# A change to a kernel

A Trainium2 kernel in raw Bass. Each change is traced through the code before it is run; then its result is given, and at the end why.

## The inputs

From the reference program:

~~~python
D_MODEL = 1024
BATCH = 1
SEQ = 1024
DEPTH = 1
DEC_BATCH = 8
DEC_SEQ = 4
PAST_LEN = 512
PAGE_SIZE = 128
CONV_W = D_MODEL // 4
POOL_W = D_MODEL // 4
N_HEADS = 8
HEAD_DIM = (D_MODEL - CONV_W - POOL_W) // N_HEADS
NSA_W = N_HEADS * HEAD_DIM
KV_HEADS = 2
GQA_GROUP = N_HEADS // KV_HEADS
KV_W = KV_HEADS * HEAD_DIM
CONV_WIDTH = 31
CONV_BUF = CONV_WIDTH - 1
POOL_WINDOWS = (2, 4, 8, 16)
POOL_GROUP_W = POOL_W // len(POOL_WINDOWS)
POOL_BUF = max(POOL_WINDOWS) - 1
CMP_STRIDE = 16
CMP_BLOCK = 2 * CMP_STRIDE
SLC_BLOCK = 64
SLC_TOPK = 16
WINDOW = 512
Q_BLOCK = 128
NUM_BUCKETS = 32
MAX_DISTANCE = 128
D_FF = -(-(8 * D_MODEL) // (3 * 256)) * 256
EPS = 1e-6
NEG = -1e30
FORCE = 1e4
OFF_POOL = 2 * CONV_W
OFF_Q = OFF_POOL + POOL_W
OFF_KV = OFF_Q + NSA_W
OFF_GATE = OFF_KV + 6 * KV_W
IN_W = OFF_GATE + 3 * N_HEADS
kernel_name = 'hybrid_conv_pool_nsa_decoder_step'
~~~

The reference program's inputs, by name, type and shape:

~~~text
x_prompt: float32 [1, 1024, 1024]
x_sample: float32 [8, 4, 1024]
cache_cmp_kv: float32 [1, 40, 128, 2, 2, 64]
cache_slc_kv: float32 [1, 40, 128, 2, 2, 64]
cache_win_kv: float32 [1, 8, 512, 2, 2, 64]
state_conv: float32 [1, 8, 30, 256]
state_pool: float32 [1, 8, 15, 256]
page_table: int32 [8, 4]
rel_bias: float32 [32, 8]
norm1: float32 [1, 1024]
w_in: float32 [1, 1024, 2072]
conv_dw: float32 [1, 31, 256]
conv_b: float32 [1, 256]
conv_ln_g: float32 [1, 256]
conv_ln_b: float32 [1, 256]
pool_w: float32 [1, 4, 64, 64]
pool_scale: float32 [1, 256]
cmp_pe_k: float32 [1, 32, 64]
cmp_wk: float32 [1, 32, 64, 64]
cmp_pe_v: float32 [1, 32, 64]
cmp_wv: float32 [1, 32, 64, 64]
w_out: float32 [1, 1024, 1024]
norm2: float32 [1, 1024]
w_gu: float32 [1, 1024, 5632]
w_down: float32 [1, 2816, 1024]
final_norm: float32 [1024]
~~~

## The kernel

This version passes the check below. Parts that the changes do not touch are left out, as marked.

~~~python
import math
from contextlib import ExitStack
import numpy as np
import concourse.bass as bass
from concourse import mybir
F32 = mybir.dt.float32
F32R = mybir.dt.float32r
I32 = mybir.dt.int32
ALU = mybir.AluOpType
ACT = mybir.ActivationFunctionType
AX = mybir.AxisListType.X
P = 128
D = 1024
T = 1024
NB, NS = 8, 4
TS = NB * NS
TT = T + TS
NT = T // P
KD = D // P
PAST, PAGE = 512, 128
NPG = PAST // PAGE
CONV_W, POOL_W, NH, HD, KVH = 256, 256, 8, 64, 2
GQ = NH // KVH
CW, CB = 31, 30
PB = 15
WINS = (2, 4, 8, 16)
STRIDE, CBLK, WINDOW = 16, 32, 512
# ... lines 28 to 30 left out
KF = DFF // P
# ... lines 32 to 34 left out
KVC = 6 * KVH * HD
KVG = KVC + 3 * NH
IN_W = OFF_KV + KVG
NCH = TT // 3
GE, UE = CB + NS, PB + NS
GLU_L = CB + T + NB * GE
U_L = PB + T + NB * UE
Y_L = GLU_L - CB
FT = 2
NF = KF // FT
NLOOP = (NF - 3) // 2
WB = KD
WGU, WDN = 2 * FT, KD
DLO, DHI = -160, 256
ND = DHI - DLO + 1
BAND = 3 * P
C_ID, C_OH, C_MN, C_MW, C_MC = 0, 128, 416, 480, 484
C_GM, C_VA, C_IW, C_FX, C_SEL, C_END = 612, 636, 637, 639, 669, 925
CMPN = 15
KC_L = NB * PAST + TT
KC_N = KC_L // STRIDE - 1
# ... lines 56 to 82 left out
        for G in range(2):
# ... lines 84 to 101 left out
SJOBS = [(G, br) for G in range(2) for br in range(3)]
# ... lines 103 to 125 left out
    places, last, at = [], [0] * 4, 0
# ... lines 127 to 137 left out
ZTILES = [CONV_W, 0, CONV_W + P, P, OFF_POOL, OFF_POOL + P]
NZ = len(ZTILES) + GQ
# ... lines 140 to 149 left out
            keys += [("P", j, k) for k in range(len(s_groups(j)))]
# ... lines 151 to 157 left out
PUNIT = {k: n for n, k in enumerate([k for k in UNIT if k[0] in "Pt"])}
KUNIT = {k: n for n, k in enumerate([k for k in UNIT if k[0] == "kp"])}
NPT = 3
def build(nc, A, out):
    ctx = ExitStack()
    with ctx:
        def sem(name):
            return ctx.enter_context(nc.semaphore(name))
        def sb(name, shape, at=ctx, dt=F32):
# ... lines 167 to 171 left out
        bank = [t[:, 512 * k:512 * k + 512] for t in (psA, psB, psC, psD) for k in range(2)]
        scores = [psA, psB]
        cpk = sb("cpk", [P, C_END])
        avg = sb("avg", [P, P])
        featT = sb("featT", [P, KD, TT])
        gB = sb("gB", [P, D])
# ... lines 178 to 180 left out
        stat, ms, rstd = small[:, 2:11], small[:, 11:20], small[:, 20:29]
# ... lines 182 to 194 left out
        ctab = sb("ctab", [P, NH, CMPN], mid)
        stab = sb("stab", [P, 320], mid)
# ... lines 197 to 202 left out
        wring = ring[:, 0:3 * D].rearrange("p (s k n) -> p s k n", s=3, k=KD)
        xring = ring[:, 3 * D:5 * D].rearrange("p (s n) -> p s n", s=2)
        ysq = ring[:, 0:2 * TT].rearrange("p (c t) -> p c t", c=2)
        ystd = ring[:, 2 * TT:3 * TT]
        yc = ring[:, 3 * TT:5 * TT].rearrange("p (c t) -> p c t", c=2)
        kvw = sb("kvw", [P, KD, KVG], early)
        dT = sb("dT", [P, 2, TT], early)
        poolbd = sb("poolbd", [P, 2, P], early)
        ybuf = sb("ybuf", [P, 2, GLU_L], early)
        glu = sb("glu", [P, 2, GLU_L], early)
        uex = sb("uex", [P, 2, U_L], early)
# ... lines 214 to 219 stand in the diff
        sqjunk = pl[:, 1, 0:D]
        dflat = dT[:, :, :].rearrange("p c t -> p (c t)")
        rbias, rbias4 = dflat[0:33, 0:NH], dflat[:, 16:16 + NH]
        fvec = dflat[0:NH, 64:64 + BAND]
        tsel = dflat[:, 448:576]
        distt = dflat[0:33, 576:576 + ND + BAND]
        lastT = stin[0:32, :, :]
# ... lines 227 to 264 left out
        fH = sb("fH", [P, KD, TT], dt=F32R)
        fL = sb("fL", [P, KD, TT], dt=F32R)
        wraw = sb("wraw", [P, 2, KD, P])
        wH = sb("wH", [P, 2, KD, P], dt=F32R)
        wL = sb("wL", [P, 2, KD, P], dt=F32R)
# ... lines 270 to 272 left out
        backT = sb("backT", [P, 2, TT], back0)
        xn2 = sb("xn2", [P, 2, D], back0)
        back0.close()
        aH = sb("aH", [P, 2, FT, TT], dt=F32R)
        aL = sb("aL", [P, 2, FT, TT], dt=F32R)
        yT = featT
        yo = [xflat for xflat in (hid[:, :, :].rearrange("p a b -> p (a b)")[:, 0:D],
                                  wraw[:, 0].rearrange("p k n -> p (k n)"))]
        aH_sq = yT[:, 0, 0:D]
# ... lines 282 to 288 stand in the diff
            "dve pool pairsum pool_used pool_d conv_done mean_mm yc_done sq2_done var_mm std_done inv_done norm_done "
            "mix_done pool_mm newcols_done last_turn last_ev stores pzero "
            "late_zero turn_fill turn_drain page_in0 page_in1 page_in2 page_in3 cmpw_in0 cmpw_in1 cmpw_in2 cmpw_used cmp_mm pos_done cmp_ev posr_in "
            "gate_mm gate_ev qbd_done score_mm score_in exp_done probT_used keys_used out_done rec_done scaled o_ev "
            "x2_in mixH_done mixL_done raw_in0 raw_in1 wH_done wL_done unit_mm back_ev back_turn x_add "
            "sq3 ms3 rstd3 xn3 turn3 evac3a evac3d silu_done hid_done aH_done aL_done y_add gain2_in gain3_in "
# ... lines 295 to 298 left out
        chunks = [(NCH * n, NCH) for n in range(3)]
        lnchunks = [(0, 512), (512, 512), (T, TS)]
        POOL_BANKS = ((0, 1, 2), (3, 6, 7))
        def smp(t, L, ext, lo, n):
            return t[:, L:].rearrange("p (b g) -> p b g", g=ext)[:, :, lo:lo + n]
# ... lines 304 to 313 left out
        def ffn_order(eng, gu, dn):
# ... lines 315 to 324 left out
            dn(f, at)
            gu(f + 2, at + WDN)
            dn(f + 1, at + WDN + WGU)
# ... lines 328 to 339 stand in the diff
                return sp.dma_start(dst[0:n, :], src)
            w_in = A["w_in"][0].rearrange("(k p) n -> p k n", p=P)
            def load_z(m):
                slot, q = wring[:, m % 3], m - len(ZTILES)
                if m >= 3:
                    sp.wait_ge(s["z_mm"], m - 2)
                if q < 0:
                    sp.dma_start(slot, w_in[:, :, ZTILES[m]:ZTILES[m] + P]).then_inc(s[f"w_in{m % 3}"], 32)
                else:
# ... lines 349 to 361 stand in the diff
                for t, name in ((convb, "conv_b"), (lng, "conv_ln_g"), (lnb, "conv_ln_b"), (pscale, "pool_scale")):
                    sp.dma_start(t, A[name][0].rearrange("(c p) -> p c", p=P)).then_inc(s["chan_in"], 16)
# ... lines 364 to 372 stand in the diff
                r = slice(HD * (g % 2), HD * (g % 2) + HD)
                sp.dma_start(poolbd[r, g // 2, r], A["pool_w"][0, g]).then_inc(s["poolw_in"], 16)
            sp.dma_start(tri[:, :], A["c_tri"]).then_inc(s["tri_in"], 16)
            sp.wait_ge(s["fvec_out"], 16)
            band = bass.AP(tensor=scratch, offset=P - 1, ap=[[BAND - 1, P], [P * BAND, NH], [1, 2 * P]])
            sp.dma_start(btab[:, :, :], band).then_inc(s["btab_in"], 16)
            sp.dma_start(posr[:, 0, 0:HD], A["cmp_pe_k"][0]).then_inc(s["posr_in"], 16)
            sp.dma_start(posr[:, 0, HD:P], A["cmp_pe_k"][0]).then_inc(s["posr_in"], 16)
            sp.dma_start(posr[:, 1, 0:HD], A["cmp_pe_v"][0]).then_inc(s["posr_in"], 16)
            sp.dma_start(posr[:, 1, HD:P], A["cmp_pe_v"][0]).then_inc(s["posr_in"], 16)
# ... lines 383 to 406 left out
            def load_pages(pj):
                G, br = pj // 2, 1 + pj % 2
# ... lines 409 to 433 left out
            for m in range(KD):
                if m == 2:
                    sp.wait_ge(s["o_ev"], NT)
                    for i in range(NT + 1):
                        load_x(xt[:, i, :], i).then_inc(s["x2_in"], 16)
                    sp.dma_start(gB[:, :], A["norm2"].to_broadcast([P, D])).then_inc(s["gain2_in"], 16)
# ... lines 440 to 458 left out
            sp.wait_ge(s["xn3"], NT + 1)
            sp.dma_start(gB[:, :], A["final_norm"][None, :].to_broadcast([P, D])).then_inc(s["gain3_in"], 16)
            for i in range(NT + 1):
                sp.wait_ge(s["y_done"], i + 1)
                n = tile_rows(i)
                dst = out["y_prompt"][0, P * i:P * i + P, :] if i < NT else out["y_sample"].rearrange("b t d -> (b t) d")
                sp.dma_start(dst, yo[i % 2][0:n, :]).then_inc(s[f"y_out{i % 2}"], 16)
# ... lines 466 to 469 left out
        @block.tensor
        def _(pe):
# ... lines 472 to 511 stand in the diff
                    if p < 4:
# ... lines 513 to 523 stand in the diff
                    for c in range(2):
                        turn_tile(bank[6][0:30, P * c:P * c + P], glu[:, c, T:CB + T], P)
                        turn_tile(bank[6][0:15, 256 + P * c:256 + P * c + P], uex[:, c, T:PB + T], P)
                    for c in range(2):
                        turn_tile(bank[7][0:TS, P * c:P * c + P], newcols[:, c, :], P)
                        mm = turn_tile(bank[7][0:TS, 256 + P * c:256 + P * c + P], newcols[:, 2 + c, :], P)
                    mm.then_inc(s["last_turn"], 1)
            nturn = [0]
            def turn(key, parts, first=None):
# ... lines 533 to 537 left out
                for at, n, srcap in parts:
                    m = srcap.free_size()
                    mm = turn_tile(bank[4 + u % 2][0:m, at:at + n], srcap, n)
                mm.then_inc(s["turn_fill"], 1)
            pe.wait_ge(s["kvw_in"], 16)
            pe.wait_ge(s["zc_done"], NZ - 4)
            hk = KVG // 2
            def channel_mean(src, done):
                for n, (at, w) in enumerate(lnchunks):
                    for c in range(2):
                        mm = pe.matmul(bank[4 + n][:, 0:w], avg[:, :], src(c, at, w), start=(c == 0), stop=(c == 1))
                mm.then_inc(s[done], 1)
# ... lines 550 to 553 left out
            for i in range(NT + 1):
# ... lines 555 to 557 left out
                for hf in range(2):
                    for k in range(KD):
                        mm = pe.matmul(bank[2 * (i % 2) + hf][0:n, 0:hk], featT[:, k, P * i:P * i + n],
                                       kvw[:, k, hk * hf:hk * hf + hk], start=(k == 0), stop=(k == KD - 1))
                mm.then_inc(s["kv_mm"], 1)
# ... lines 563 to 577 left out
            for c in range(2):
                for n, (at, w) in enumerate(chunks):
                    mm = pe.matmul(bank[POOL_BANKS[c][n]][:, 0:w], poolbd[:, c, :], dT[:, c, at:at + w], start=True, stop=True)
# ... lines 581 to 593 left out
            for kv in range(2):
                srcT = cvT if kv else ckT
                for l in range(CBLK):
# ... lines 597 to 599 left out
                    mm = pe.matmul(bank[kv][:, 0:KC_N], cmpw[:, q % 3, l % 8, :],
# ... lines 601 to 614 left out
            def score(j):
# ... lines 616 to 621 left out
                else:
                    pj = 2 * i + br - 1
                    pe.wait_ge(s[f"page_in{pj}"], 256 if br == 1 else 64)
                    for b in range(5):
                        if b < 4:
                            turn(("kp", j, b), [(P * x, P, page_slot(pj, b)[:, x, 0:P]) for x in range(NPG)])
                        if b >= 1:
# ... lines 629 to 633 left out
                            mm = pe.matmul(sc[r, PAST:PAST + TS], qbd[:, i, r], knewT[:, br - 1, :], start=True, stop=True)
                mm.then_inc(s["score_mm"], 1)
            def values(j, k):
# ... lines 637 to 641 left out
                if br == 0:
                    mm = pe.matmul(o[:, 0:P], pt[:, 0:P], vctok[:, 1 + i, :], start=True, stop=True)
                else:
                    for b in range(4):
                        r = slice(32 * b, 32 * b + 32)
                        ob = o[r, P * br:P * br + P]
                        if k == 0:
                            slot = page_slot(2 * i + br - 1, b)
                            for x in range(NPG):
                                mm = pe.matmul(ob, pt[:, P * x + 32 * b:P * x + 32 * b + 32], slot[:, x, P:2 * P],
                                               start=(x == 0), stop=False)
                        else:
                            c = 256 * br + P
                            mm = pe.matmul(ob, pt[0:TS, 32 * b:32 * b + 32], kvtok[0:TS, NT, c:c + P],
# ... lines 656 to 676 left out
            def p_score(n, r):
# ... lines 678 to 682 left out
                for c in range(0, w, 512):
                    mm = pe.matmul(sc[:, c:min(w, c + 512)], qT[gp, r, P * i:P * i + P], keys[:, c:min(w, c + 512)],
                                   start=True, stop=True)
                mm.then_inc(s["score_mm"], 1)
            def p_values(n, x):
# ... lines 688 to 698 left out
                mm = pe.matmul(bank[6 + i % 2][HD * g:HD * g + HD, :], v, probT[PUNIT[("t", n, x)] % NPT][0:m, :],
                               start=(x == 0 and br == 1), stop=(br == 0))
                mm.then_inc(s["probT_used"], 1)
            for scored, tiles in steps():
                if scored:
                    p_score(*scored)
                for n, x in tiles:
                    if x == 0:
                        pe.wait_ge(s["scaled"], GQ * (n + 1))
                    c, m = g_tiles(n)[x]
                    turn(("t", n, x), [(P * r, P, prob(n, r)[:, c:c + m]) for r in range(GQ)])
                    if pend:
# ... lines 711 to 726 stand in the diff
                    if u >= 2:
                        pe.wait_ge(s["x_add"], u - 1)
                    for x in range(3):
                        i = 3 * q + x
                        n = tile_rows(i)
                        mm = turn_tile(bank[6 + q0[0] % 2][0:n, P * x:P * x + P], srcT[:, P * i:P * i + n], P)
                    q0[0] += 1
                    mm.then_inc(s["back_turn"], 1)
            q0 = [0]
            pe.wait_ge(s["exp_done"], NSJ + GQ * NG)
            for m in range(KD + 1):
                if m < KD:
                    unit(m, m % 2, KD, fH, fL, lambda n: pe.wait_ge(s["back_ev"], m - 1) if m >= 2 and n == 0 else None,
                         lambda n, k: pe.wait_ge(s["mixL_done"], k + 1) if m == n == 0 else None)
# ... lines 741 to 750 stand in the diff
                    else:
                        free = lambda n: pe.wait_ge(s["hid_done"], F * 3 + (n - 2)) if x == 3 else before(f, 7, n)
                    unit(w + x, x % 2, KD, fH, fL, free)
            def before(f, m, n):
                if isinstance(f, int) and f == 0:
                    return
                if isinstance(f, int) and f == 1:
# ... lines 758 to 760 left out
            def dn(f, w):
                last = not isinstance(f, int) or f < NF - 1
                pe.wait_ge(s["aL_done"], (f + 1) * (3 * FT))
                par = dn_par[0] % 2
                dn_par[0] += 1
                for m in range(KD):
                    if m >= 2 or not last:
                        D_ = f * KD + (m - 2)
                        free = lambda n: pe.wait_ge(s["y_add"], D_ * 3 + (n + 2))
                    else:
# ... lines 771 to 800 stand in the diff
                    continue
                sc_.wait_ge(s["z_mm"], m + 1)
                if m == 2:
                    sc_.wait_ge(s["glu_done"], 1)
                for n, (at, w) in enumerate(chunks):
# ... lines 806 to 817 left out
                if m == 8:
                    sc_.wait_ge(s["last_turn"], 1)
                    sc_.wait_ge(s["state_turn"], 1)
                    sc_.copy(lastT[0:30, 0, :], bank[6][0:30, 0:256])
                    sc_.copy(lastT[0:15, 1, :], bank[6][0:15, 256:512])
                    sc_.copy(lastT[:, 2:4, :], bank[7][0:TS, :].rearrange("p (k n) -> p k n", k=2)).then_inc(s["last_ev"], 1)
# ... lines 824 to 979 left out
            for k in range(KD):
                if k == 4:
                    sc_.wait_ge(s["o_ev"], NT)
                sc_.copy(fH[:, k, :], featT[:, k, :]).then_inc(s["mixH_done"], 1)
            for m in range(KD):
                if m >= 1:
                    round_w(m + 1, (m + 1) % 2, KD)
                sc_.wait_ge(s["unit_mm"], m + 1)
                if m >= 2:
                    sc_.wait_ge(s["back_turn"], 3 * (m - 1))
                for n, (at, w) in enumerate(chunks):
                    op = sc_.copy(backT[:, m % 2, at:at + w], bank[3 * (m % 2) + n][:, 0:w])
# ... lines 992 to 995 left out
            for i in range(NT + 1):
                n = tile_rows(i)
                if i + 2 <= NT:
                    square(1, i + 2)
# ... lines 1000 to 1006 stand in the diff
                gu_par[0] += 1
                for x in range(2 * FT):
                    F = f * FT + x // 2
                    nxt_dn = x == 2 * FT - 1 and not (isinstance(f, int) and f == 0)
                    round_w(w + (x + 1), (x + 1) % 2, FT if nxt_dn else KD)
                    sc_.wait_ge(s["unit_mm"], w + (x + 1))
                    for n in range(3):
# ... lines 1014 to 1017 left out
                        else:
                            sc_.wait_ge(s["hid_done"], F * 3 + (n + 1))
                            at, cw = chunks[n]
                            sc_.copy(aH[:, par, x // 2, at:at + cw], hid[:, n, :]).then_inc(s["aH_done"], 1)
# ... lines 1022 to 1035 left out
        def _(dve):
# ... lines 1037 to 1039 left out
                op.then_inc(s["dve"], 1)
                dve.wait_ge(s["dve"], chain[0])
            dve.memset(mhalf, -0.5)
# ... lines 1043 to 1072 stand in the diff
                        dve.wait_ge(s[sq_], base + i + 1)
                        dve.tensor_scalar(ms[0:n, i:i + 1], stat[0:n, i:i + 1], 1.0 / D, EPS, ALU.mult, ALU.add
                                          ).then_inc(s[ms_], 1)
                    if i >= 2 and filled:
                        p, n1 = i - 2, tile_rows(i - 2)
                        dve.wait_ge(s[filled], p + 1)
                        if callable(evd):
# ... lines 1080 to 1086 stand in the diff
                        if i == 0:
                            dve.wait_ge(s[gain], 16)
# ... lines 1089 to 1096 stand in the diff
                for n, (at, w) in enumerate(chunks):
                    for lo, hi, dst in ext_cols(glu, c, at, w, CB, GE, CB):
                        a, b = bank[3 + n][:, lo:hi], sig[:, at + lo:at + hi]
                        if lo:
                            a, b = (v.rearrange("p (b t) -> p b t", t=NS) for v in (a, b))
                        op = dve.tensor_tensor(dst, a, b, ALU.mult)
                op.then_inc(s["glu_done"], 1)
            dve.wait_ge(s["glu_done"], 2)
            dve.wait_ge(s["chan_in"], 96)
            dve.wait_ge(s["pzero"], 1)
            dve.wait_ge(s["turn_x"], NT + 1)
# ... lines 1108 to 1227 left out
            def rest_w(w, par, nk):
                dve.wait_ge(s["wH_done"], w + 1)
                dve.tensor_tensor(wL[:, par, 0:nk, :], wraw[:, par, 0:nk, :], wH[:, par, 0:nk, :].bitcast(F32), ALU.subtract
                                  ).then_inc(s["wL_done"], 1)
# ... lines 1232 to 1242 left out
            def add_back(u0, m, par):
                cols = slice(P * m, P * m + P)
                for q in range(3):
                    dve.wait_ge(s["back_turn"], u0 + q + 1)
                    b = bank[6 + (u0 + q) % 2].rearrange("p (x n) -> p x n", n=P)
                    k = 3 if q < 2 else 2
                    x = xt[:, 3 * q:3 * q + k, cols]
                    op = dve.tensor_tensor(x, x, b[:, 0:k], ALU.add)
                    if q == 2:
                        op = dve.tensor_tensor(xt[0:TS, NT, cols], xt[0:TS, NT, cols], b[0:TS, 2], ALU.add)
                    op.then_inc(s["x_add"], 1)
# ... lines 1254 to 1258 left out
            for m in range(KD + 1):
# ... lines 1260 to 1262 left out
                if m >= 1:
                    add_back(3 * (m - 1), m - 1, 0)
            dve.wait_ge(s["x_add"], 3 * KD)
            def rest_norm(i):
                n = tile_rows(i)
# ... lines 1268 to 1274 stand in the diff
                 "gain2_in", 0, lambda i: dve.wait_ge(s["turn3"], i - 1) if i >= 2 else None)
            def gu(f, w):
                par = gu_par[0] % 2
                gu_par[0] += 1
                for x in range(2 * FT):
                    F = f * FT + x // 2
                    nxt_dn = x == 2 * FT - 1 and not (isinstance(f, int) and f == 0)
# ... lines 1282 to 1284 left out
                    dve.wait_ge(s["unit_mm"], w + (x + 1))
                    for y in range(4):
# ... lines 1287 to 1290 left out
                        if y >= 1:
                            n = y - 1
                            at, cw = chunks[n]
                            dve.wait_ge(s["aH_done"], F * 3 + (n + 1))
                            dve.tensor_tensor(aL[:, par, x // 2, at:at + cw], hid[:, n, :],
                                              aH[:, par, x // 2, at:at + cw].bitcast(F32), ALU.subtract).then_inc(s["aL_done"], 1)
            def dn(f, w):
                for m in range(KD):
                    if m < KD - 1:
                        rest_w(w + (m + 1), (m + 1) % 2, FT)
                    elif not isinstance(f, int) or f < NF - 3 + 1:
# ... lines 1302 to 1316 stand in the diff
                 lambda i: dve.wait_ge(s[f"y_out{i % 2}"], 16 * (i // 2)) if i >= 2 else None)
        @block.gpsimd
        def _(pool):
            nst = [0]
            def store(dst, src_):
                nst[0] += 1
                pool.dma_start(dst, src_).then_inc(s["stores"], 16)
            for c in range(2):
                pool.memset(glu[:, c, 0:CB], 0.0)
                pool.memset(uex[:, c, 0:PB], 0.0)
            pool.memset(poolbd[:, :, :], 0.0).then_inc(s["pzero"], 1)
            pool.memset(tsel, 0.0).then_inc(s["pool"], 1)
            pool.wait_ge(s["table_in"], 96)
            pool.wait_ge(s["pool"], 1)
            ts = tsel.rearrange("p (b h t) -> p b h t", b=4, h=NH)
            for t in range(NS):
                r = slice(32 * t, 32 * t + 32)
# ... lines 1334 to 1348 stand in the diff
            pool.wait_ge(s["zc_done"], 2)
            pool.wait_ge(s["state_ev"], 2)
            pool.wait_ge(s["glu_done"], 2)
            step = [1]
            for c in range(2):
                for k, src_ in ((c, smp(glu[:, c, :], CB + T, GE, CB, NS)), (2 + c, smp(uex[:, c, :], PB + T, UE, PB, NS))):
                    op = pool.tensor_copy(newcols[:, k, :].rearrange("p (b t) -> p b t", t=NS), src_)
# ... lines 1356 to 1361 left out
            for c in range(2):
# ... lines 1363 to 1366 left out
                if c == 0:
                    pool.tensor_tensor(b[hi, 3:], a[hi, 3:], a[hi, 1:-2], ALU.add).then_inc(s["pairsum"], 1)
                    pool.wait_ge(s["last_ev"], 1)
                    pool.dma_start(out["new_conv_prompt"], lastT[0:CB, 0, :]).then_inc(s["last_out"], 16)
                    pool.dma_start(out["new_pool_prompt"], lastT[0:PB, 1, :]).then_inc(s["last_out"], 16)
                    for b_ in range(NB):
                        r = slice(NS * b_, NS * b_ + NS)
                        pool.dma_start(out["new_conv_sample"][b_, CB - NS:], lastT[r, 2, :]).then_inc(s["last_out"], 16)
                        pool.dma_start(out["new_pool_sample"][b_, PB - NS:], lastT[r, 3, :]).then_inc(s["last_out"], 16)
                else:
                    plink(pool.tensor_tensor(b[:, 3:], a[:, 3:], a[:, 1:-2], ALU.add))
                    plink(pool.tensor_tensor(a[:, 7:], b[:, 7:], b[:, 3:-4], ALU.add))
                    pool.tensor_tensor(b[hi, 15:], a[hi, 15:], a[hi, 7:-8], ALU.add).then_inc(s["pairsum"], 1)
# ... lines 1380 to 1385 left out
            for g in range(KVH):
                gp = slice(HD * g, HD * g + HD)
                for G in range(2):
                    for b_ in range(4):
                        dst = qbd[gp, G, 32 * b_ + 16 * g:32 * b_ + 16 * g + 16].rearrange("p (r t) -> p r t", t=NS)
# ... lines 1391 to 1427 left out
    feed, A = {}, {}
    for n, a in arrays.items():
        feed[f"in_{n}"] = a
        A[n] = nc.dram_tensor(f"in_{n}", a.shape, mybir.dt.from_np(a.dtype), kind="ExternalInput").ap()
# ... lines 1432 to 1435 left out
~~~

## The check

Each version is built for the chip and then run in the instruction-level simulator with its race detector on. The run must end, and the outputs must be finite and agree with the reference within bounds. A version can fail by a data race, a semaphore race, a deadlock, NaN or inf, wrong values, a read of memory that it has not written, or a refusal by the build. The simulator fills memory that was never written with NaN and refuses most reads of bytes that still belong to an earlier tile.

## Change 1, to the kernel above

~~~diff
--- before.py
+++ after.py
@@ -214,6 +214,9 @@
         pl = sb("pl", [P, 2, U_L], early)
         stin = sb("stin", [P, 4, 256], early)
         newcols = sb("newcols", [P, 4, TS], early)
+        kflat = kvw[:, :, :].rearrange("p k n -> p (k n)")
+        def x_tile(i):
+            return xring[:, i % NT, :] if i < 2 or i == NT else kflat[:, D * (i - 2):D * (i - 1)]
         yflat = ybuf[:, :, :].rearrange("p c n -> p (c n)")
         xn = [yflat[:, 0:D], yflat[:, D:2 * D]]
         sig = pl[:, 0, 0:TT]
@@ -282,7 +285,7 @@
         sqb = wraw[:, 1].rearrange("p k n -> p (k n)")
         scratch = nc.dram_tensor("bias_scratch", [NH, P, BAND], F32, kind="Internal")
         names = (
-            "const_in table_in gain_in x_in0 x_in1 state_in w_in0 w_in1 w_in2 kvw_in ptab_in chan_in poolw_in "
+            "const_in table_in gain_in x_in0 x_in1 x_in2 x_in3 x_in4 x_in5 x_in6 x_in7 x_in8 state_in w_in0 w_in1 w_in2 kvw_in ptab_in chan_in poolw_in "
             "tri_in table_mm table_ev fvec_ev fvec_out btab_in tsel_done prep "
             "sq_done ms_done rstd_done xn_done turn_x evac_xa evac_xd state_turn state_ev "
             "z_mm sig_done glu_done zc_done kv_mm kv_ev gates_done valid_done last_out "
@@ -328,12 +331,6 @@
             dn(f + 2, at + 2 * WDN + WGU)
         @block.sync
         def _(sp):
-            sp.dma_start(cpk[:, :], A["c_pack"]).then_inc(s["const_in"], 16)
-            sp.dma_start(distt, A["c_dist"]).then_inc(s["table_in"], 16)
-            sp.dma_start(rbias[0:32, :], A["rel_bias"]).then_inc(s["table_in"], 16)
-            for t in range(NS):
-                sp.dma_start(rbias4[32 * t:32 * t + 32, :], A["rel_bias"]).then_inc(s["table_in"], 16)
-            sp.dma_start(gB[:, :], A["norm1"].to_broadcast([P, D])).then_inc(s["gain_in"], 16)
             def load_x(dst, i):
                 n = tile_rows(i)
                 src = A["x_prompt"][0, P * i:P * i + P, :] if i < NT else A["x_sample"].rearrange("b t d -> (b t) d")
@@ -349,13 +346,26 @@
                     for g in range(KVH):
                         c = OFF_Q + HD * (GQ * g + q)
                         sp.dma_start(slot[:, :, HD * g:HD * g + HD], w_in[:, :, c:c + HD]).then_inc(s[f"w_in{m % 3}"], 16)
-            for i in range(2):
-                load_x(xring[:, i], i).then_inc(s[f"x_in{i}"], 16)
+            load_x(x_tile(0), 0).then_inc(s["x_in0"], 16)
+            sp.dma_start(cpk[:, :], A["c_pack"]).then_inc(s["const_in"], 16)
+            load_x(x_tile(1), 1).then_inc(s["x_in1"], 16)
+            sp.dma_start(distt, A["c_dist"]).then_inc(s["table_in"], 16)
+            sp.dma_start(rbias[0:32, :], A["rel_bias"]).then_inc(s["table_in"], 16)
+            for t in range(NS):
+                sp.dma_start(rbias4[32 * t:32 * t + 32, :], A["rel_bias"]).then_inc(s["table_in"], 16)
+            sp.dma_start(gB[:, :], A["norm1"].to_broadcast([P, D])).then_inc(s["gain_in"], 16)
+            load_x(x_tile(2), 2).then_inc(s["x_in2"], 16)
             for k in range(2):
                 sp.dma_start(stin[0:120, k, :], A["state_conv"][0, 4 * k:4 * k + 4].rearrange("b t c -> (b t) c")
                              ).then_inc(s["state_in"], 16)
             sp.dma_start(stin[0:120, 2, :], A["state_pool"][0].rearrange("b t c -> (b t) c")).then_inc(s["state_in"], 16)
+            load_x(x_tile(3), 3).then_inc(s["x_in3"], 16)
+            load_x(x_tile(4), 4).then_inc(s["x_in4"], 16)
             load_z(0)
+            for i in range(5, NT):
+                load_x(x_tile(i), i).then_inc(s[f"x_in{i}"], 16)
+            sp.wait_ge(s["xn_done"], 1)
+            load_x(x_tile(NT), NT).then_inc(s[f"x_in{NT}"], 16)
             load_z(1)
             load_z(2)
             with nc.allow_non_contiguous_dma(reason="per-channel vectors"):
@@ -364,9 +374,7 @@
                 for c in range(2):
                     sp.dma_start(convw[:, c, :], A["conv_dw"][0].rearrange("k (c p) -> c p k", p=P)[c]
                                  ).then_inc(s["chan_in"], 16)
-            for i in range(2, NT + 1):
-                sp.wait_ge(s["xn_done"], i - 1)
-                load_x(xring[:, i % 2], i).then_inc(s[f"x_in{i % 2}"], 16)
+            sp.wait_ge(s["xn_done"], NT)
             sp.dma_start(kvw[:, :, :], w_in[:, :, OFF_KV:]).then_inc(s["kvw_in"], 16)
             sp.wait_ge(s["pzero"], 1)
             for g in range(4):
@@ -472,40 +480,58 @@
             def turn_tile(dst, src, n):
                 return pe.transpose(dst, src, ident[0:n, 0:n])
             pe.wait_ge(s["const_in"], 16)
-            pe.wait_ge(s["table_in"], 16 * 6)
-            pe.wait_ge(s["prep"], 1)
-            pe.matmul(bank[0][0:NH, 0:BAND], rbias, distt[:, ND:ND + BAND], start=True, stop=True).then_inc(s["table_mm"], 1)
-            for c in range(CMPN):
-                at = -(CBLK - 1) - STRIDE * (c - 8) - DLO
-                mm = pe.matmul(bank[1][:, NH * c:NH * c + NH], distt[:, at:at + P], rbias, start=True, stop=True)
-            mm.then_inc(s["table_mm"], 1)
-            pe.wait_ge(s["tsel_done"], 1)
-            pe.matmul(bank[2][:, 0:288], tsel, cpk[:, C_OH:C_OH + 288], start=True, stop=True).then_inc(s["table_mm"], 1)
-            pe.wait_ge(s["state_in"], 48)
-            for k in range(2):
-                for c in range(2):
-                    q = 2 * k + c
-                    turn_tile(bank[6][:, 120 * q:120 * q + 120], stin[0:120, k, P * c:P * c + P], 120)
-            for c in range(2):
-                mm = turn_tile(bank[7][:, 120 * c:120 * c + 120], stin[0:120, 2, P * c:P * c + P], 120)
-            mm.then_inc(s["state_turn"], 1)
-            pe.wait_ge(s["table_ev"], 2)
-            pe.wait_ge(s["fvec_ev"], 1)
-            def turn_norm(xs, done, filled, eva, evd):
+            def turn_norm(xs, done, filled, eva, evd, between):
                 for i in range(NT + 1):
                     n = tile_rows(i)
                     pe.wait_ge(s[done], i + 1)
-                    if i >= 3:
-                        pe.wait_ge(s[eva], i - 2)
-                        pe.wait_ge(s[evd], i - 2)
+                    if i >= 2:
+                        pe.wait_ge(s[eva], i - 1)
+                        pe.wait_ge(s[evd], i - 1)
                     for k in range(KD):
-                        b = bank[2 * (i % 3) + k // 4]
+                        b = bank[4 + 2 * (i % 2) + k // 4]
                         mm = turn_tile(b[:, P * (k % 4):P * (k % 4) + n], xs[i % 2][0:n, P * k:P * k + P], n)
                     mm.then_inc(s[filled], 1)
-            turn_norm(xn, "xn_done", "turn_x", "evac_xa", "evac_xd")
-            pe.wait_ge(s["evac_xa"], NT + 1)
-            pe.wait_ge(s["evac_xd"], NT + 1)
-            for m in range(NZ):
+                    between(i)
+            def tables():
+                pe.wait_ge(s["table_in"], 16 * 6)
+                pe.wait_ge(s["prep"], 1)
+                pe.matmul(bank[0][0:NH, 0:BAND], rbias, distt[:, ND:ND + BAND], start=True, stop=True).then_inc(s["table_mm"], 1)
+                for c in range(CMPN):
+                    at = -(CBLK - 1) - STRIDE * (c - 8) - DLO
+                    mm = pe.matmul(bank[1][:, NH * c:NH * c + NH], distt[:, at:at + P], rbias, start=True, stop=True)
+                mm.then_inc(s["table_mm"], 1)
+                pe.wait_ge(s["tsel_done"], 1)
+                pe.matmul(bank[2][:, 0:288], tsel, cpk[:, C_OH:C_OH + 288], start=True, stop=True).then_inc(s["table_mm"], 1)
+                pe.wait_ge(s["state_in"], 48)
+                for k in range(2):
+                    for c in range(2):
+                        q = 2 * k + c
+                        turn_tile(bank[3][:, 120 * q:120 * q + 120], stin[0:120, k, P * c:P * c + P], 120)
+                for c in range(2):
+                    mm = turn_tile(bank[1][:, 128 + 120 * c:248 + 120 * c], stin[0:120, 2, P * c:P * c + P], 120)
+                mm.then_inc(s["state_turn"], 1)
+            def z_chunk(m, n):
+                at, w = chunks[n]
+                for k in range(KD):
+                    mm = pe.matmul(bank[3 * (m % 2) + n][:, 0:w], wring[:, m % 3, k, :], featT[:, k, at:at + w],
+                                   start=(k == 0), stop=(k == KD - 1))
+                if n == 2:
+                    mm.then_inc(s["z_mm"], 1)
+            def z_between(i):
+                if i == 1:
+                    tables()
+                for n, after in ((0, 4), (1, 7), (2, 8)):
+                    if i == after:
+                        if n == 0:
+                            pe.wait_ge(s["table_ev"], 2)
+                            pe.wait_ge(s["fvec_ev"], 1)
+                            pe.wait_ge(s["state_ev"], 2)
+                            pe.wait_ge(s["w_in0"], 32)
+                        pe.wait_ge(s["evac_xa"], 3 * n + 3)
+                        pe.wait_ge(s["evac_xd"], 3 * n + 3)
+                        z_chunk(0, n)
+            turn_norm(xn, "xn_done", "turn_x", "evac_xa", "evac_xd", z_between)
+            for m in range(1, NZ):
                 pe.wait_ge(s[f"w_in{m % 3}"], 32 * (m // 3 + 1))
                 if m >= 2:
                     p = m - 2
@@ -513,11 +539,8 @@
                         pe.wait_ge(s["glu_done" if p % 2 else "sig_done"], p // 2 + 1)
                     else:
                         pe.wait_ge(s["zc_done"], p - 3)
-                for n, (at, w) in enumerate(chunks):
-                    for k in range(KD):
-                        mm = pe.matmul(bank[3 * (m % 2) + n][:, 0:w], wring[:, m % 3, k, :], featT[:, k, at:at + w],
-                                       start=(k == 0), stop=(k == KD - 1))
-                mm.then_inc(s["z_mm"], 1)
+                for n in range(3):
+                    z_chunk(m, n)
                 if m == 7:
                     pe.wait_ge(s["state_ev"], 2)
                     pe.wait_ge(s["newcols_done"], 1)
@@ -711,16 +734,20 @@
                         p_values(*pend.pop())
                     pend.append((n, x))
             p_values(*pend.pop())
+            def unit_chunk(par, nk, mH, mL, n, ready):
+                at, cw = chunks[n]
+                for k in range(nk):
+                    ready(n, k)
+                    for wt, mv in ((wH, mH), (wH, mL), (wL, mH)):
+                        mm = pe.matmul(bank[3 * par + n][:, 0:cw], wt[:, par, k, :], mv[:, k, at:at + cw],
+                                       start=(k == 0 and mv is mH and wt is wH), stop=(k == nk - 1 and wt is wL))
+                if n == 2:
+                    mm.then_inc(s["unit_mm"], 1)
             def unit(w, par, nk, mH, mL, free, ready=lambda n, k: None):
                 pe.wait_ge(s["wL_done"], w + 1)
-                for n, (at, cw) in enumerate(chunks):
+                for n in range(3):
                     free(n)
-                    for k in range(nk):
-                        ready(n, k)
-                        for wt, mv in ((wH, mH), (wH, mL), (wL, mH)):
-                            mm = pe.matmul(bank[3 * par + n][:, 0:cw], wt[:, par, k, :], mv[:, k, at:at + cw],
-                                           start=(k == 0 and mv is mH and wt is wH), stop=(k == nk - 1 and wt is wL))
-                mm.then_inc(s["unit_mm"], 1)
+                    unit_chunk(par, nk, mH, mL, n, ready)
             def turn_back(u0, srcT, m):
                 for q in range(3):
                     u = u0 + q
@@ -741,10 +768,17 @@
                 if m >= 1:
                     pe.wait_ge(s["back_ev"], m)
                     turn_back(3 * (m - 1), backT[:, (m - 1) % 2, :], m - 1)
-            turn_norm([xn2[:, 0, :], xn2[:, 1, :]], "xn3", "turn3", "evac3a", "evac3d")
-            pe.wait_ge(s["evac3d"], NT + 1)
+            def gate_between(i):
+                for n, after in ((0, 4), (1, 7), (2, 8)):
+                    if i == after:
+                        pe.wait_ge(s["wL_done"], WB + 1)
+                        pe.wait_ge(s["evac3d"], 3 * n + 3)
+                        unit_chunk(0, KD, fH, fL, n, lambda n, k: None)
+            turn_norm([xn2[:, 0, :], xn2[:, 1, :]], "xn3", "turn3", "evac3a", "evac3d", gate_between)
             def gu(f, w):
                 for x in range(2 * FT):
+                    if isinstance(f, int) and f == x == 0:
+                        continue
                     F = f * FT + x // 2
                     if x % 2 == 0:
                         free = lambda n: pe.wait_ge(s["silu_done"], F * 3 + (n - 2)) if x == 2 else before(f, 6, n)
@@ -771,30 +805,31 @@
                         F = f * FT + (2 * FT - 1)
                         free = lambda n: pe.wait_ge(s["silu_done" if m == 0 else "hid_done"], F * 3 + (n + 1))
                     unit(w + m, m % 2, FT, aH[:, par], aL[:, par], free)
-                    if isinstance(f, int) and f == NF - 1 and m >= 1:
-                        turn_y(m - 1)
+                    if isinstance(f, int) and f == NF - 1 and m >= 2:
+                        turn_y(m - 2)
             def turn_y(m):
                 pe.wait_ge(s["y_add"], 3 * (KD * (NF - 1) + m + 1) + 1)
                 turn_back(3 * (KD + m), yT[:, m, :], m)
             dn_par = [0]
             ffn_order(pe, gu, dn)
+            turn_y(KD - 2)
             turn_y(KD - 1)
         @block.scalar
         def _(sc_):
             for i in range(NT + 1):
                 n = tile_rows(i)
-                sc_.wait_ge(s[f"x_in{i % 2}"], 16 * (i // 2 + 1))
+                sc_.wait_ge(s[f"x_in{i}"], 16)
                 if i >= 1:
                     sc_.wait_ge(s["sq_done"], i)
-                sc_.activation(sqjunk[0:n, :], xring[0:n, i % 2, :], ACT.Square, accum_out=stat[0:n, i:i + 1]
+                sc_.activation(sqjunk[0:n, :], x_tile(i)[0:n, :], ACT.Square, accum_out=stat[0:n, i:i + 1]
                                ).then_inc(s["sq_done"], 1)
                 if i >= 1:
                     p = i - 1
                     sc_.wait_ge(s["turn_x"], p + 1)
-                    sc_.copy(featT[:, 0:4, P * p:P * p + P], bank[2 * (p % 3)].rearrange("p (k t) -> p k t", k=4)
+                    sc_.copy(featT[:, 0:4, P * p:P * p + P], bank[4 + 2 * (p % 2)].rearrange("p (k t) -> p k t", k=4)
                              ).then_inc(s["evac_xa"], 1)
             sc_.wait_ge(s["turn_x"], NT + 1)
-            sc_.copy(featT[:, 0:4, T:TT], bank[2 * (NT % 3)].rearrange("p (k t) -> p k t", k=4)[:, :, 0:TS]
+            sc_.copy(featT[:, 0:4, T:TT], bank[4 + 2 * (NT % 2)].rearrange("p (k t) -> p k t", k=4)[:, :, 0:TS]
                      ).then_inc(s["evac_xa"], 1)
             for m in range(NZ):
                 if m in (1, 3):
@@ -1000,7 +1035,7 @@
                 sc_.wait_ge(s["turn3"], i + 1)
                 for hf in range(2):
                     op = sc_.copy(fH[:, 4 * hf:4 * hf + 4, P * i:P * i + n],
-                                  bank[2 * (i % 3) + hf].rearrange("p (k t) -> p k t", k=4)[:, :, 0:n])
+                                  bank[4 + 2 * (i % 2) + hf].rearrange("p (k t) -> p k t", k=4)[:, :, 0:n])
                 op.then_inc(s["evac3a"], 1)
             def gu(f, w):
                 par = gu_par[0] % 2
@@ -1043,30 +1078,32 @@
             dve.memset(epsc, EPS)
             dve.memset(avg[:, :], 1.0 / CONV_W)
             dve.memset(rbias[32:33, :], 1.0).then_inc(s["prep"], 1)
-            dve.wait_ge(s["table_mm"], 1)
-            dve.tensor_copy(fvec, bank[0][0:NH, 0:BAND]).then_inc(s["fvec_ev"], 1)
-            dve.wait_ge(s["table_mm"], 2)
-            dve.tensor_copy(ctab[:, :, :], bank[1][:, 0:CMPN * NH].rearrange("p (c h) -> p h c", h=NH)
-                            ).then_inc(s["table_ev"], 1)
-            dve.wait_ge(s["table_mm"], 3)
-            dve.tensor_copy(stab[:, 0:128], bank[2][:, 0:128])
-            for G in range(2):
-                dve.tensor_tensor(stab[:, 128 + 32 * G:160 + 32 * G], bank[2][:, 128:160],
-                                  cpk[:, C_MN + 32 * G:C_MN + 32 * G + 32], ALU.add)
-            dve.tensor_tensor(stab[:, 192:320], bank[2][:, 160:288], cpk[:, C_MC:C_MC + 128], ALU.add
-                              ).then_inc(s["table_ev"], 1)
-            dve.wait_ge(s["state_turn"], 1)
-            for c in range(2):
-                for k in range(2):
-                    dst = smp(glu[:, c, :], CB + T, GE, 0, CB)[:, 4 * k:4 * k + 4]
-                    q = 120 * (2 * k + c)
-                    op = dve.tensor_copy(dst, bank[6][:, q:q + 120].rearrange("p (b t) -> p b t", t=CB))
-            op.then_inc(s["state_ev"], 1)
-            for c in range(2):
-                op = dve.tensor_copy(smp(uex[:, c, :], PB + T, UE, 0, PB), bank[7][:, 120 * c:120 * c + 120].rearrange(
-                    "p (b t) -> p b t", t=PB))
-            op.then_inc(s["state_ev"], 1)
-            def norm(xs, outs, sq_, ms_, rs_, xn_, filled, evd, gain, base, free):
+            def tables():
+                dve.wait_ge(s["table_mm"], 1)
+                dve.tensor_copy(fvec, bank[0][0:NH, 0:BAND]).then_inc(s["fvec_ev"], 1)
+                dve.wait_ge(s["table_mm"], 2)
+                dve.wait_ge(s["state_turn"], 1)
+                dve.tensor_copy(ctab[:, :, :], bank[1][:, 0:CMPN * NH].rearrange("p (c h) -> p h c", h=NH)
+                                ).then_inc(s["table_ev"], 1)
+                dve.wait_ge(s["table_mm"], 3)
+                dve.tensor_copy(stab[:, 0:128], bank[2][:, 0:128])
+                for G in range(2):
+                    dve.tensor_tensor(stab[:, 128 + 32 * G:160 + 32 * G], bank[2][:, 128:160],
+                                      cpk[:, C_MN + 32 * G:C_MN + 32 * G + 32], ALU.add)
+                dve.tensor_tensor(stab[:, 192:320], bank[2][:, 160:288], cpk[:, C_MC:C_MC + 128], ALU.add
+                                  ).then_inc(s["table_ev"], 1)
+                dve.wait_ge(s["state_turn"], 1)
+                for c in range(2):
+                    for k in range(2):
+                        dst = smp(glu[:, c, :], CB + T, GE, 0, CB)[:, 4 * k:4 * k + 4]
+                        q = 120 * (2 * k + c)
+                        op = dve.tensor_copy(dst, bank[3][:, q:q + 120].rearrange("p (b t) -> p b t", t=CB))
+                op.then_inc(s["state_ev"], 1)
+                for c in range(2):
+                    op = dve.tensor_copy(smp(uex[:, c, :], PB + T, UE, 0, PB), bank[1][:, 128 + 120 * c:248 + 120 * c].rearrange(
+                        "p (b t) -> p b t", t=PB))
+                op.then_inc(s["state_ev"], 1)
+            def norm(xs, outs, sq_, ms_, rs_, xn_, filled, evd, gain, base, free, between=lambda i: None):
                 for i in range(NT + 3):
                     n = tile_rows(i)
                     if i <= NT:
@@ -1080,7 +1117,7 @@
                             evd(p)
                         else:
                             dve.tensor_copy(featT[:, 4:8, P * p:P * p + n1],
-                                            bank[2 * (p % 3) + 1].rearrange("p (k t) -> p k t", k=4)[:, :, 0:n1]
+                                            bank[5 + 2 * (p % 2)].rearrange("p (k t) -> p k t", k=4)[:, :, 0:n1]
                                             ).then_inc(s[evd], 1)
                     if i <= NT:
                         dve.wait_ge(s[rs_], base + i + 1)
@@ -1089,8 +1126,10 @@
                         free(i)
                         dve.scalar_tensor_tensor(out=outs[i % 2][0:n, :], in0=xs(i)[0:n, :], scalar=rstd[0:n, i:i + 1],
                                                  in1=gB[0:n, :], op0=ALU.mult, op1=ALU.mult).then_inc(s[xn_], 1)
-            norm(lambda i: xring[:, i % 2, :], xn, "sq_done", "ms_done", "rstd_done", "xn_done", "turn_x", "evac_xd",
-                 "gain_in", 0, lambda i: dve.wait_ge(s["turn_x"], i - 1) if i >= 2 else None)
+                    between(i)
+            norm(x_tile, xn, "sq_done", "ms_done", "rstd_done", "xn_done", "turn_x", "evac_xd",
+                 "gain_in", 0, lambda i: dve.wait_ge(s["turn_x"], i - 1) if i >= 2 else None,
+                 lambda i: tables() if i == 2 else None)
             for c in range(2):
                 dve.wait_ge(s["sig_done"], c + 1)
                 dve.wait_ge(s["z_mm"], 2 * c + 2)
@@ -1268,7 +1307,7 @@
                 dve.wait_ge(s["evac3a"], i + 1)
                 for hf in range(2):
                     o = (slice(None), slice(4 * hf, 4 * hf + 4), slice(P * i, P * i + n))
-                    op = dve.tensor_tensor(fL[o], bank[2 * (i % 3) + hf].rearrange("p (k t) -> p k t", k=4)[:, :, 0:n],
+                    op = dve.tensor_tensor(fL[o], bank[4 + 2 * (i % 2) + hf].rearrange("p (k t) -> p k t", k=4)[:, :, 0:n],
                                            fH[o].bitcast(F32), ALU.subtract)
                 op.then_inc(s["evac3d"], 1)
             norm(lambda i: xt[:, i, :], [xn2[:, 0, :], xn2[:, 1, :]], "sq3", "ms3", "rstd3", "xn3", "turn3", rest_norm,
@@ -1302,15 +1341,16 @@
                         rest_w(w + KD, 0, KD)
                     elif f < NF - 1:
                         rest_w(w + KD, 0, FT)
+                    if isinstance(f, int) and f == NF - 1 and m >= 2:
+                        add_back(3 * (KD + m - 2), m - 2, 0)
                     dve.wait_ge(s["unit_mm"], w + (m + 1))
                     dve.wait_ge(s["y_add"], (f * KD + m) * 3 + 1)
                     for n, (at, cw) in enumerate(chunks):
                         y = yT[:, m, at:at + cw]
                         dve.tensor_tensor(y, y, bank[3 * (m % 2) + n][:, 0:cw], ALU.add).then_inc(s["y_add"], 1)
-                    if isinstance(f, int) and f == NF - 1 and m >= 1:
-                        add_back(3 * (KD + m - 1), m - 1, 0)
             gu_par = [0]
             ffn_order(dve, gu, dn)
+            add_back(3 * (2 * KD - 2), KD - 2, 0)
             add_back(3 * (2 * KD - 1), KD - 1, 0)
             dve.wait_ge(s["x_add"], 6 * KD)
             norm(lambda i: xt[:, i, :], yo, "sq3", "ms3", "rstd3", "y_done", None, None, "gain3_in", NT + 1,
@@ -1334,15 +1374,16 @@
                 for b in range(4):
                     op = pool.tensor_copy(ts[r, b, :, t], rbias4[r, :])
             op.then_inc(s["tsel_done"], 1)
-            pool.wait_ge(s["fvec_ev"], 1)
-            pool.dma_start(scratch.ap(), fvec[:, None, :].to_broadcast([NH, P, BAND])).then_inc(s["fvec_out"], 16)
             def rstds(ms_, rs_, base):
                 pool.wait_ge(s["prep"], 1)
                 for i in range(NT + 1):
                     n = tile_rows(i)
                     pool.wait_ge(s[ms_], base + i + 1)
                     pool.tensor_tensor(rstd[0:n, i:i + 1], ms[0:n, i:i + 1], mhalf[0:n, :], ALU.pow).then_inc(s[rs_], 1)
+            pool.wait_ge(s["tsel_done"], 1)
             rstds("ms_done", "rstd_done", 0)
+            pool.wait_ge(s["fvec_ev"], 1)
+            pool.dma_start(scratch.ap(), fvec[:, None, :].to_broadcast([NH, P, BAND])).then_inc(s["fvec_out"], 16)
             store(out["new_win_sample"][:, 0:WINDOW - NS], A["cache_win_kv"][0].rearrange("b t a g d -> b t (a g d)")[:, NS:])
             store(out["new_conv_sample"][:, 0:CB - NS], A["state_conv"][0][:, NS:])
             store(out["new_pool_sample"][:, 0:PB - NS], A["state_pool"][0][:, NS:])
~~~

### Trace

Step 1. Hunks in order.
- `x_tile(i)`: tiles 0, 1 and 8 in `xring`, tiles 2..7 in `kflat`, a flat view of `kvw`.
- Names: `x_in2`..`x_in8` added.
- Sync: constant loads interleaved with x loads; tile 8 waits `xn_done` 1; `kvw` load waits `xn_done` 8.
- PE: table and state matmuls become `tables()`, run after tile 1; state transposes move from banks 6, 7 to 3 and 1; `turn_norm` uses banks 4..7; unit z 0 is split over tiles 4, 7, 8.
- PE back end: `unit_chunk`, `gate_between`, first gate unit skipped in `gu`; `turn_y` one unit later.
- ACT: new x semaphores and banks.
- DVE: `tables()` after norm tile 2, `add_back` delayed, new banks.
- Pool: `rstds` before the `fvec` store, plus a `tsel_done` wait.

Step 2. Does `kflat` hold six tiles? KVG = 768 + 24 = 792, so `kvw` has 8 × 792 = 6336 floats. Tile 7 takes 5120:6144, inside. `xring[:, i % NT, :]` gives slots 0, 1 and, for i = 8, slot 0. `wring` ends at 3D, where `xring` begins, so the z weight loads do not meet it.

Step 3. Are reused x bytes ordered? Tile 8 overwrites slot 0 after `sp.wait_ge(s["xn_done"], 1)`. DVE produced xn 0 after waiting for `sq_done`, so both the ACT square and the DVE multiply of tile 0 are over. `kvw` is loaded after `xn_done` 8, meaning tiles 0..7 are consumed by both engines, and tile 8 is not in `kvw`. PE still waits `kvw_in` 16. Each x semaphore now carries exactly one DMA and one threshold, 16, so no two loads can share a count. DVE has no x wait of its own; the `sq_done` chain from ACT's `x_in` wait covers it.

Step 4. Can the front end deadlock? Sync issues x0, x1, constants, tables, gain, x2, state, x3, x4, w0, x5..x7 with no wait.
- Pool builds `tsel` on `table_in` 96 alone, then enters `rstds`.
- DVE i = 0, 1: `xn_done` 1, 2. PE fills tiles 0 and 1, then `tables()` waits only for `table_in`, `prep`, `tsel_done`, `state_in` 48, none dependent on DVE norm progress.
- DVE i = 2: evacuates tile 0, signals `xn_done` 3, then `tables()`. PE supplies `table_mm` 1..3 and `state_turn` without waiting on DVE.
- PE i = 2 needs `evac_xa` 1 and `evac_xd` 1; both precede the DVE tables.
- PE i = 4 waits `table_ev` 2, `fvec_ev`, `state_ev` 2, `w_in0` 32 and both evacuations at 3. ACT evacuates tile 2 in its i = 3 trip; DVE in its i = 4 trip, needing `turn_x` 3, already given.
- PE i = 8 waits both at 9; DVE reaches that at i = 10, ACT after its loop. Both need `turn_x` 9, raised before `between(8)`.

Pool's `fvec_ev` wait is now after all nine rstds. Sync's `fvec_out` wait comes after `xn_done` 8, and nothing before tile 8's rstd needs it.

Step 5. Do z chunks read finished columns? Chunks are 0:352, 352:704, 704:1056. Waits 3, 6, 9 cover 384, 768 and all 1056 columns. Meanwhile ACT and DVE write later columns only. `z_mm` rises once, at n = 2, as before.

Step 6. PSUM in the front. Bank 1 holds 15 × 8 = 120 table columns and 128:368 state columns; bank 3 holds 480. PE writes bank 1 twice, and DVE might read it between: `dve.wait_ge(s["state_turn"], 1)` before `ctab` closes that. DVE reads bank 0 while PE writes 1, 2, 3, which are other banks. Chunk 0 in bank 0 follows `fvec_ev`; bank 1's last reader is counted by `state_ev` 2. Unit m = 1 uses banks 3, 4, 5: bank 3 is covered by `state_ev` 2 and banks 4, 5 by evacuations 9. The transpose's and `start`'s clearing of bits harms nothing, since no accumulation is open in those banks: chunk 0 closes before later transposes, which use banks 4..7.

Step 7. Two-deep transposes. Tile i uses banks 4,5 or 6,7; the wait at i ≥ 2 for i-1 evacuations means tile i-2 is out. ACT reads `4 + 2 * (p % 2)`, DVE `5 + 2 * (p % 2)`; tile 8 lands in 4, 5, and ACT's last copy reads bank 4. All readers match.

Step 8. Has `fvec`, living in `dT`, lost protection by its later store? The later writer of `dT` is left out. The kernel waits for the DMA's completion through `fvec_out`, so the ordering can rest on that semaphore or its successors, and those are intact. PE's reads of `tsel`, `distt` and `rbias` are published by `table_mm`. The scratch readback still waits `fvec_out` 16.

Step 9. Gate unit. Its number is WB = 8, parity 0, banks 0..2. PE has waited `back_ev` 8, so banks 0..5 were copied out. Banks 6, 7 were read by `add_back` before DVE could signal xn3. Is wL of unit 8 ready without PE finishing the norm? ACT rounds it at m = 7 by `round_w(m + 1, ...)`. DVE's `rest_w` for it is in left-out lines; the printed `gu` in ACT starts at w + 1, and the printed stretch of DVE from `x_add` through `gu`'s start contains no such call, so it can sit only in the m loop's lines 1260 to 1262 or in `gu`'s left-out lines. By symmetry with ACT it belongs to the former; this is the one unseen dependency. `fL` is counted by `evac3d`, and DVE waits `evac3a` before it, so `fH` is covered too. Chunk waits 3, 6, 9 are again enough. The square junk here, `aH_sq`, is in `yT`, not wH or wL.

Step 10. After the skip, x = 1 uses banks 3..5. The removed `evac3d` 9 wait is replaced by the one for n = 2. `unit_mm` reaches 9 once. ACT's and DVE's `rest_norm` readers both moved to banks 4..7; DVE reads a pair only after ACT's `evac3a` for it, and ACT's next copy is in the other pair.

Step 11. Delayed turn-back, last `dn`.
- m = 2: DVE does `rest_w(w + 3)`, then `add_back(24, 0)`, waiting `back_turn` 25. PE unit 2 needs `wL_done` w + 3, given in DVE trip 1, and `y_add` of m = 0, done. Then `turn_y(0)` needs y 0, done. Transposes u = 25, 26 wait `x_add` 24, 25: 24 is already reached, and 25 is supplied by `add_back` as it goes.
- m = 3: unit 3's weights precede `add_back` 0, and y 1 is done.
- m = 7: `add_back(39, 5)` matches `turn_y(5)`. After the loop PE does 6 and 7; DVE does u0 = 42 and 45. Sequence and bank parity agree, and all 48 `x_add` counts appear.

ACT's rounding for unit w + 3 would need at most unit w + 1 finished, which PE does before unit 2.

Step 12. Semaphores: the printed names come to roughly 120 after the additions, below the 256 on the core that the Trainium skill's overview gives, of which some are reserved. Operands: VectorE reads one PSUM input at a time, and GpSimd touches no PSUM.

Step 13. Weighing. No fault is found. The riskiest accesses are x tiles in `kvw`, closed by `sp.wait_ge(s["xn_done"], NT)`, and the shared bank 1, closed by the added `state_turn` wait. The residue is the unseen place of `rest_w` for unit 8. The forecast is that the version passes.

Verdict before the run: it passes the check (chance of passing: 88 in 100).

### Result

The version passed the check.

## Why change 1 passed

A near version failed with a data race:

~~~text
RaceCondition: Serialization hazard (Pool instruction with Q7 core 0 reading SBUF partitions 32-47 then Pool instruction with Q7 core 2 reading SBUF partitions 32-47): the earlier instruction is Pool instruction #18 and engine Pool is only synchronized with Pool instructions through #10 when the current instruction issues; two Q7 cores both reading, or both writing, the same 16 SBUF partitions at the same time can corrupt data and hang the Pool engine (seen on trn2 hardware). Make the Pool engine wait for the earlier instruction's completion before it issues the current one.
Earlier instruction:
[cut]
~~~

From that version to this one:

~~~diff
--- before.py
+++ after.py
@@ -1083,4 +1083,5 @@
                 dve.tensor_copy(fvec, bank[0][0:NH, 0:BAND]).then_inc(s["fvec_ev"], 1)
                 dve.wait_ge(s["table_mm"], 2)
+                dve.wait_ge(s["state_turn"], 1)
                 dve.tensor_copy(ctab[:, :, :], bank[1][:, 0:CMPN * NH].rearrange("p (c h) -> p h c", h=NH)
                                 ).then_inc(s["table_ev"], 1)
@@ -1380,4 +1381,5 @@
                     pool.wait_ge(s[ms_], base + i + 1)
                     pool.tensor_tensor(rstd[0:n, i:i + 1], ms[0:n, i:i + 1], mhalf[0:n, :], ALU.pow).then_inc(s[rs_], 1)
+            pool.wait_ge(s["tsel_done"], 1)
             rstds("ms_done", "rstd_done", 0)
             pool.wait_ge(s["fvec_ev"], 1)
~~~

The easiest break was on GpSimd. The `tsel` copies read `rbias4[r, :]` with `r = slice(32 * t, 32 * t + 32)`. The core map counts from the operand's start, so at t = 1 core 0 reads partitions 32-47. The rstd `pool.tensor_tensor` starts at partition 0, and there core 2 reads 32-47.

In the earlier kernel DVE waited `table_mm` 3 before `norm`. PE raises that only after `tsel_done`, so `ms_done` already implied finished copies. The change runs `tables()` at `i == 2`, after the first `ms_done`, and moves `rstds` up. `pool.wait_ge(s["tsel_done"], 1)` restores the order.

The near version lacks that line, and its message names exactly core 0 then core 2 reading 32-47. The pair is likely a t = 1 copy and the first rstd; the message prints no source lines. The rule comes from the message. The GpSimd page also says consecutive Pool instructions are no barrier between cores.

The other differing line, DVE's `state_turn` wait, keeps the `ctab` read of bank 1 apart from PE's state transposes into bank 1. The PSUM page calls such overlap a collision. The near version's failure on that point is not run.

On a chip. No chip run of this version is shown, and a pass in the simulator leaves that open.

The trace in hindsight. The forecast was right. Step 6 closed one real risk, bank 1, by the added `state_turn` wait. The other was missed: step 1 lists the `tsel_done` wait, but step 4 says only that Pool "then enters `rstds`", and step 12 checks GpSimd for PSUM alone, so the shared partitions 32-47 were never tested. Step 4 is false in "Sync issues x0, x1, constants": `c_pack` is issued between x0 and x1, without effect on the result. Step 9 rests on left-out lines for the place of `rest_w` for unit 8, argued by symmetry; the pass settles that doubt for the simulator. Step 8 leaves the later writer of `dT` unseen, and the pass settles that likewise.

To carry over. When a reordering lets a GpSimd instruction run before the wait that used to imply an earlier one's completion, compare the start partitions of both and map the Q7 cores from each start. When transposes move into a PSUM bank that already holds another result, check that its reader waits for the last write to that bank, or that the transposes wait for the reader.
